# A change to a kernel

A Trainium2 kernel in raw Bass. Each change is traced through the code before it is run; then its result is given, and at the end why.

## The inputs

From the reference program:

~~~python
D_MODEL = 1024
BATCH = 1
SEQ = 512
DEPTH = 1
EPS = 1e-6
GLA_HEADS = 4
GLA_DK = 64
GLA_DV = 128
GLA_GATE_RANK = 16
GLA_TAU = 16.0
GLA_CHUNK = 64
DSA_HEADS = 8
DSA_Q_RANK = 256
DSA_KV_RANK = 128
DSA_HEAD_DIM = 64
DSA_V_DIM = 64
IDX_HEADS = 8
IDX_DIM = 32
DSA_TOPK_MAX = 256
Q_BLOCK = 128
MLSTM_HEADS = 4
MLSTM_DQK = 64
MLSTM_DV = 128
MLSTM_CONV = 4
MLSTM_CHUNK = 64
N_EXPERTS = 64
TOP_K = 6
N_GROUPS = 8
TOPK_GROUPS = 4
EXPERT_FF = 256
SHARED_FF = 256
ROUTED_SCALE = 2.5
TOKEN_BLOCK = 128
GLA_QK = GLA_HEADS * GLA_DK
GLA_V = GLA_HEADS * GLA_DV
DSA_V = DSA_HEADS * DSA_V_DIM
MLSTM_QK = MLSTM_HEADS * MLSTM_DQK
MLSTM_V = MLSTM_HEADS * MLSTM_DV
IN_SIZES = (GLA_QK, GLA_QK, GLA_V, GLA_V, GLA_GATE_RANK,
            DSA_Q_RANK, DSA_KV_RANK, IDX_DIM, IDX_HEADS,
            MLSTM_QK, MLSTM_QK, MLSTM_V, MLSTM_HEADS, MLSTM_HEADS, MLSTM_V,
            3 * D_MODEL)
N_IN = sum(IN_SIZES)
kernel_name = 'hybrid_gla_dsa_mlstm_moe'
~~~

The reference program's inputs, by name, type and shape:

~~~text
x: float32 [1, 512, 1024]
c: float32 [1, 1024]
ada_w: float32 [1, 1024, 6144]
ada_b: float32 [1, 6144]
norm_mix: float32 [1, 1024]
norm_ffn: float32 [1, 1024]
w_in: float32 [1, 1024, 6592]
gla_w_a2: float32 [1, 16, 256]
gla_b_a: float32 [1, 256]
gla_norm: float32 [1, 512]
dsa_norm_q: float32 [1, 256]
dsa_norm_kv: float32 [1, 128]
dsa_w_uq: float32 [1, 256, 8, 64]
dsa_w_uk: float32 [1, 128, 8, 64]
dsa_w_uv: float32 [1, 128, 8, 64]
dsa_w_qi: float32 [1, 256, 8, 32]
mlstm_conv: float32 [1, 4, 512]
mlstm_b_i: float32 [1, 4]
mlstm_b_f: float32 [1, 4]
mlstm_norm: float32 [1, 512]
w_up_a: float32 [1, 512, 1024]
w_up_b: float32 [1, 512, 1024]
w_up_c: float32 [1, 512, 1024]
w_o: float32 [1, 1024, 1024]
router_w: float32 [1, 1024, 64]
router_bias: float32 [1, 64]
exp_w_gate: float32 [1, 64, 1024, 256]
exp_w_up: float32 [1, 64, 1024, 256]
exp_w_down: float32 [1, 64, 256, 1024]
sh_w_gate: float32 [1, 1024, 256]
sh_w_up: float32 [1, 1024, 256]
sh_w_down: float32 [1, 256, 1024]
norm_final: float32 [1024]
~~~

## The kernel

This version passes the check below. Parts that the changes do not touch are left out, as marked.

~~~python
from contextlib import ExitStack
import numpy as np
import concourse.bass as bass
from concourse import mybir
F32 = mybir.dt.float32
F32R = mybir.dt.float32r
I32 = mybir.dt.int32
U32 = mybir.dt.uint32
ALU = mybir.AluOpType
ACT = mybir.ActivationFunctionType
AX = mybir.AxisListType.X
P = 128
# ... lines 13 to 24 left out
def tile_cols(i, n=P):
    return slice(i * n, (i + 1) * n)
def merge_steps():
    return [(m, b) for m in range(0, 8, 2) for b in range(3)]
def wo_order():
# ... lines 30 to 45 stand in the diff
        out += [(f"msA{h - 1}", "root_ready", h)] if h >= 1 else []
    out += [(f"mb{c}", "mb_ready", c + 1) for c in range(3)]
# ... lines 48 to 51 left out
    for h in range(4):
        out += [(f"bm{h}", "SW_ready", 4 * h + 4), (f"bt{h}", "floor_ready", h + 1)]
        out += [(f"scC{h}{j}", "SW_ready", 4 * h + j + 1) for j in range(4)]
# ... lines 55 to 66 stand in the diff
    for n in range(-1, 8):
        if n < 7:
# ... lines 69 to 89 left out
def hybrid_kernel(nc, a, out):
# ... lines 91 to 102 left out
    with ctx:
        sems = {}
        def sem(name):
            if name not in sems:
                sems[name] = ctx.enter_context(nc.semaphore(name))
            return sems[name]
        def sb(name, shape, dt=F32):
            return ctx.enter_context(nc.sbuf_tensor(name, shape, dt))
        def sb_two(name, shape):
            with nc.sbuf_tensor(name, shape, F32) as plain:
                pass
            parts = sb(name + "_parts", shape, F32R)
# ... lines 115 to 120 left out
        RING = 3
        ring, ringp = sb_two("ring", [P, 2 * RING, 2048])
# ... lines 123 to 128 stand in the diff
        negc = sb("negc", [P, P])
        small = sb("small", [P, T])
        prow = sb("prow", [53, P])
        par = sb("par", [P, 53])
        stat = sb("stat", [P, 16])
        epsc = sb("epsc", [P, 1])
        cs = sb("cs", [P, 8])
        c_in = sb("c_in", [P, 8])
        mod1 = sb("mod1", [P, 16])
        modcol = sb("modcol", [P, 32])
        bif = sb("bif", [4, 2])
        iota = sb("iota", [P, P])
        iota_e = iota[:, 0:E]
        wcol = sb("wcol", [P, TT, 8])
# ... lines 143 to 170 left out
        S = ra.take(2, TT, 2, P)
# ... lines 172 to 183 left out
        w_a2 = sb("w_a2", [16, 256])
# ... lines 185 to 210 left out
        wi0 = sb("wi0", [8, T])
        top8 = sb("top8", [P, 8])
# ... lines 213 to 221 left out
        rm.at = 6144
# ... lines 223 to 244 left out
        re.at = 12288
# ... lines 246 to 266 left out
        base, ntile, uend = rr.take(E), rr.take(E), rr.take(E)
        slotA = rr.take(E)
        rbias = sb("rbias", [P, E])
        wk = sb("wk", [P, TT, 8])
        slotf, sloti = sb("slotf", [P, TOPK]), sb("sloti", [P, 3, TOPK], I32)
        placef = sb("placef", [P, 2, TOPK])
        row1 = sb("row1", [P, TT, TOPK])
        LISTS = UNITS + 2
        toks, rows_y, absent = (sb(n, [P, LISTS], I32) for n in ("toks", "rows_y", "absent"))
# ... lines 276 to 278 left out
        ucolf = sb("ucolf", [E, 1])
        ucmp = sb("ucmp", [E, 96])
        uexp = sb("uexp", [1, 96], I32)
        npair = sb("npair", [1, 1], I32)
        npf = sb("npf", [1, 64])
        npg = sb("npg", [1, 1])
        iota_u = iota[0:E, 0:96]
        tok_of = [sb(f"tok_of{b}", [P, 1], I32) for b in range(2)]
        row_of = [sb(f"row_of{b}", [P, 1], I32) for b in range(2)]
        eall = sb("eall", [P, TT, 8])
# ... lines 289 to 303 left out
        def load(name, parts, last, split=True):
            n = len(loads)
            loads.append((name, [(slot_view(n, off, *shape), src) for off, shape, src in parts], last))
            if split:
                splits.append(name)
        def load_cols(name, c, last, n=256):
            load(name, [(0, (8, n), w_in[:, :, c:c + n])], last)
# ... lines 311 to 317 stand in the diff
            load_cols(f"w_va{q}", COL["va"] + 256 * q, f"va{q}3")
        for c in range(3):
            load_cond(c)
        for q in range(2):
            load_cols(f"w_ga{q}", COL["ga"] + 256 * q, f"ga{2 * q + 1}")
# ... lines 323 to 339 left out
        load("w_rt", [(0, (8, E), a["router_w"][0].rearrange("(p j) e -> p j e", j=8))], "rt3", split=False)
        load("w_shg", [(0, (8, 256), a["sh_w_gate"][0].rearrange("(p j) f -> p j f", j=8))], "sg1", split=False)
        load("w_shu", [(0, (8, 256), a["sh_w_up"][0].rearrange("(p j) f -> p j f", j=8))], "su1", split=False)
        load("w_shd", [(0, (2, D), a["sh_w_down"][0].rearrange("(p m) n -> p m n", m=2))], "sd31", split=False)
# ... lines 344 to 349 left out
        def loaded(eng, name):
            s, v = landed[name]
            eng.wait_ge(sem(f"ring_loaded{s}"), v)
        def ring_view(name, off, *shape):
            return slot_view(load_at[name], off, *shape)
# ... lines 355 to 362 left out
        def done(eng, name):
            n = number[name]
            eng.wait_ge(sem("products_done"), n + 1)
            return bank[n % BANKS]
        wsm = r0.take(8, P)
        cond0 = [r0.take(T) for _ in range(2)]
        h32 = [r0.take(T) for _ in range(2)]
        adaw = [r0.take(8, 512) for _ in range(3)]
# ... lines 371 to 373 left out
        cond = [*condA, *condC, qlT[:, 0, :], qlT[:, 1, :]]
        wki, wki_lo = sb_two("wki", [P, 8, 32])
        wki_hi = sb("wki_hi", [P, 8, 32], F32R)
# ... lines 377 to 383 left out
        def _(sp):
# ... lines 385 to 407 left out
                const(wsm[:, :, g:g + IN_SIZES[name]], w_in[:, :, COL[name]:COL[name] + IN_SIZES[name]])
            const(wki[:, :, :], w_in[:, :, COL["k_idx"]:COL["k_idx"] + 32])
# ... lines 410 to 416 stand in the diff
                if n >= RING:
                    last = loads[n - RING][2]
# ... lines 419 to 422 left out
                for dst, src in parts:
                    sp.dma_start(dst, src).then_inc(sem(f"ring_loaded{n % RING}"), 16)
# ... lines 425 to 431 stand in the diff
                    sp.dma_start(w_uv, a["dsa_w_uv"][0].rearrange("c h d -> c (h d)")).then_inc(sem("extra_loaded"), 16)
                    sp.dma_start(w_qi, a["dsa_w_qi"][0].rearrange("(k p) h d -> p k (h d)", p=P)).then_inc(sem("extra_loaded"), 16)
                if name == "wg1":
                    sp.wait_ge(sem("oTB_ready"), 4)
                    sp.dma_start(nffn, a["norm_ffn"].to_broadcast([P, D])).then_inc(sem("extra_loaded"), 16)
                    sp.dma_start(modB, a["ada_b"][0:1, 2048:6144].to_broadcast([P, 4096]).rearrange("p (a b) -> p a b", a=4)
# ... lines 438 to 448 left out
            sp.dma_start(nfin, a["norm_final"].rearrange("(o d) -> o d", o=1).to_broadcast([P, D])).then_inc(sem("extra_loaded"), 16)
# ... lines 450 to 486 left out
        def _(pool):
            g = nc.gpsimd
            chain = [0]
            def link(ins):
                chain[0] += 1
                ins.then_inc(sem("pool_chain"), 1)
                pool.wait_ge(sem("pool_chain"), chain[0])
            g.memset(wsm, 0.0).then_inc(sem("small_cleared"), 1)
            g.memset(epsc[:], EPS)
            link(g.memset(ident[:], 0.0))
# ... lines 497 to 502 stand in the diff
                                 pattern=[[1, P]], channel_multiplier=-1))
# ... lines 504 to 510 left out
            link(g.iota(level_mask[:, 0, :], pattern=[[1, P]], base=0, channel_multiplier=0))
            link(g.iota(level_mask[:, 1, :], pattern=[[0, P]], base=0, channel_multiplier=1))
# ... lines 513 to 540 stand in the diff
            g.memset(ones4, 1.0)
# ... lines 542 to 555 stand in the diff
                g.memset(row_of[b][:, :], T * TOPK)
                ins = g.memset(xg[b], 0.0)
# ... lines 558 to 589 left out
        def _(pe):
            mm = nc.tensor.matmul
            nxt = [0]
            def begin(name):
                n = nxt[0]
                assert products[n][0] == name, (products[n][0], name)
                nxt[0] += 1
                if n >= BANKS:
                    _, s, v = products[n - BANKS]
                    pe.wait_ge(sem(s), v)
                return bank[n % BANKS]
            def end(ins):
                ins.then_inc(sem("products_done"), 1)
            pe.wait_ge(sem("consts"), 1)
            pe.wait_ge(sem("consts_loaded"), NCONST[0])
            b = begin("params")
# ... lines 606 to 616 stand in the diff
                b = begin(f"xT{j}")
                for i in range(TT):
                    ins = nc.tensor.transpose(b[:, tile_cols(i)], xn[:, i, tile_cols(j)], ident[:, :])
                end(ins)
            def triple(out, n, weights, tokens, weights_left=True, name=None):
                if name:
                    split_wait(pe, name, "hi_split")
                for j in range(n):
                    for k in range(2):
                        w, t = weights(j)[0], tokens(j)[k]
                        mm(out, w if weights_left else t, t if weights_left else w, start=(j == 0 and k == 0), stop=False)
                if name:
                    split_wait(pe, name, "lo_split")
                for j in range(n):
                    w, t = weights(j)[1], tokens(j)[0]
                    ins = mm(out, w if weights_left else t, t if weights_left else w, start=False, stop=(j == n - 1))
                end(ins)
            def project(name, piece, m, hi=None, lo=None):
# ... lines 635 to 642 left out
                triple(b[:, :], 8, lambda j: (hi[:, j, tile_cols(m)], lo[:, j, tile_cols(m)]), tokens, name=piece)
            def project_rows(name, piece, i):
                b = begin(name)
                hi, lo = hi_view(piece, 8, 256), lo_view(piece, 8, 256)
                triple(b[:, 0:256], 8, lambda j: (hi[:, j, :], lo[:, j, :]),
                       lambda j: (hT_hi[:, j, tile_cols(i)], hT_lo[:, j, tile_cols(i)]), False, piece)
# ... lines 649 to 651 left out
            for f in range(2):
                b = begin(f"la{f}")
                end(mm(b[:, :], w_a2[:, tile_cols(f)], small[0:16, :], start=True, stop=True))
            for f in range(2):
                project(f"qa{f}", "w_qa", f)
            for f in range(2):
                project(f"ka{f}", "w_ka", f)
# ... lines 659 to 664 stand in the diff
                b = begin(f"kd{f}")
                for i in range(TT):
                    ins = nc.tensor.transpose(b[:, tile_cols(i)], kd[:, f, tile_cols(i)], ident[:, :])
# ... lines 668 to 670 left out
            for i in range(3):
                for f in range(2):
                    b = begin(f"st{i}{f}")
                    end(mm(b[:, 0:256], kdr[:, i, f, :], va[:, i, 256 * f:256 * f + 256], start=True, stop=True))
            for l in range(8):
# ... lines 676 to 680 left out
                for g in range(4):
                    p0, tp = 64 * (g // 2), g % 2
                    b = begin(f"scA{l}{g}")
                    for ii in range(2):
                        for f in range(2):
                            t = tile_cols(2 * tp + ii)
# ... lines 687 to 692 stand in the diff
            pe.wait_ge(sem("intra_done"), 32)
            for h in range(5):
                if h < 4:
                    b = begin(f"oA{h}")
                    for i in range(TT):
                        if i:
                            mm(b[:, tile_cols(i)], state[:, i - 1, h // 2, :], qcz[h % 2][:, h // 2, tile_cols(i)],
                               start=True, stop=False)
                        ins = mm(b[:, tile_cols(i)], va[:, i, tile_cols(h)], S[:, h % 2, i, h // 2, :],
                                 start=(i == 0), stop=True)
                    end(ins)
                if h:
                    pe.wait_ge(sem("squares_ready"), h)
                    b = begin(f"msA{h - 1}")
                    end(mm(b[:, :], ones[:, :], sqA, start=True, stop=True))
            for c in range(3):
                column_sums(f"mb{c}", 4 + c, cond[c])
# ... lines 710 to 713 left out
            for i in range(TT):
                ins = nc.tensor.transpose(b[:, 4 * i:4 * i + 4], g4[3][:, tile_cols(i)], ident[0:4, 0:4])
# ... lines 716 to 724 left out
            def mean_square(h):
                pe.wait_ge(sem("squares_ready"), h + 5)
                b = begin(f"msC{h}")
                end(mm(b[:, :], ones[:, :], sqC, start=True, stop=True))
            for h in range(4):
                p0, f = 64 * (h % 2), h // 2
                b = begin(f"bm{h}")
                end(mm(b[:, :], sel4[:, h, :], g4[4], start=True, stop=True))
                b = begin(f"bt{h}")
                end(mm(b[:, :], sel4[:, h, :], g4[5], start=True, stop=True))
                for j in range(TT):
                    b = begin(f"scC{h}{j}")
                    end(mm(b[:, P * j:T], qkc[p0:p0 + 64, 2 + f, tile_cols(j)], qkc[p0:p0 + 64, f, P * j:T],
# ... lines 738 to 748 left out
                for j in range(TT):
                    pe.wait_ge(sem("SW_ready"), 4 * h + j + 1)
                    ins = mm(b[:, P * j:T], vc[:, j, tile_cols(h)], SW[:, j, P * j:T], start=(j == 0), stop=(j == 3))
                end(ins)
                b = begin(f"den{h}")
                for j in range(TT):
# ... lines 755 to 760 stand in the diff
                ins = mm(b[:, :], ones[:, :], sqB[:, k, :], start=(k == 0), stop=(k == 1))
# ... lines 762 to 767 stand in the diff
                ins = nc.tensor.transpose(b[:, 8 * i:8 * i + 8], wi0[:, tile_cols(i)], ident[0:8, 0:8])
            end(ins)
            pe.wait_ge(sem("extra_loaded"), 64)
            b = begin("uk")
            for m in range(4):
                ins = nc.tensor.transpose(b[:, tile_cols(m)], w_uk[:, tile_cols(m)], ident[:, :])
# ... lines 774 to 776 left out
            for i in range(TT):
                ins = nc.tensor.transpose(b[:, tile_cols(i)], cn[:, 2, tile_cols(i)], ident[:, :])
            end(ins)
            for m in range(2):
                b = begin(f"qi{m}")
                for k in range(2):
                    ins = mm(b[:, :], w_qi[:, k, tile_cols(m)], cn[:, k, :], start=(k == 0), stop=(k == 1))
# ... lines 784 to 786 left out
            for i in range(1, TT):
                for h in range(8):
                    p0 = 32 * (h % 4)
# ... lines 790 to 795 stand in the diff
                    ins = mm(b[:, :], w_uq[:, k, tile_cols(m)], cn[:, k, :], start=(k == 0), stop=(k == 1))
                end(ins)
            for c in range(3, 8):
                column_sums(f"mb{c}", 4 + c, cond[c])
            pe.wait_ge(sem("ukT_ready"), 1)
            for h in range(8):
# ... lines 802 to 804 left out
                end(mm(b[:, :], ukT[p0:p0 + 64, h // 2, :], qTb[p0:p0 + 64, h // 2, :], start=True, stop=True))
            npt = 0
            for n in range(-1, 8):
                if n < 7:
                    i, g = divmod(n + 1, 2)
                    for h in range(4 * g, 4 * g + 4):
                        pe.wait_ge(sem("ql_ready"), h + 1)
                        b = begin(f"lg{i}{h}")
                        end(mm(b[:, 0:P * (i + 1)], qlT[:, h, tile_cols(i)], cn[:, 2, 0:P * (i + 1)],
# ... lines 814 to 818 left out
                for j in range(i + 1):
                    b = begin(f"pt{i}{g}{j}")
                    for h in range(4):
                        ins = nc.tensor.transpose(b[:, tile_cols(h)], Pn[:, 4 * g + h, tile_cols(j)], ident[:, :])
                    end(ins)
                b = begin(f"ol{i}{g}")
                for j in range(i + 1):
                    npt += 1
                    pe.wait_ge(sem("PT_ready"), npt)
                    ins = mm(b[:, :], ckr[:, j, :], PT[:, j, :], start=(j == 0), stop=(j == i))
                end(ins)
            pe.wait_ge(sem("ol_ready"), 8)
            for m in range(4):
                b = begin(f"ob{m}")
                for q in range(2):
                    h = 2 * m + q
                    ins = mm(b[64 * q:64 * q + 64, :], w_uv[:, 64 * h:64 * h + 64], olT[:, h, :], start=True, stop=True)
                end(ins)
            for n, (m, br) in enumerate(merge_steps()):
# ... lines 838 to 841 left out
                for r in range(2):
                    b = begin(f"up{m + r}{br}")
                    triple(b[:, :], 4, lambda j: (hi[:, j, tile_cols(r)], lo[:, j, tile_cols(r)]),
                           lambda j: (oT_hi[br][:, j, :], oT_lo[br][:, j, :]), name=f"wu{n}")
                if n < 8:
                    b = begin(f"mr{n}")
                    pe.wait_ge(sem("diag_ready"), n + 1)
                    end(mm(b[:, :], ones[:, :], cond_merge[n % 2], start=True, stop=True))
            pe.wait_ge(sem("mT_lo_ready"), 8)
            for i, q in wo_order():
                b = begin(f"wo{i}{q}")
                hi, lo = hi_view(f"wo{q}", 8, 256), lo_view(f"wo{q}", 8, 256)
                triple(b[:, 0:256], 8, lambda j: (hi[:, j, :], lo[:, j, :]),
                       lambda j: (mT_hi[:, j, tile_cols(i)], mT_lo[:, j, tile_cols(i)]), False, f"wo{q}")
            pe.wait_ge(sem("h2_ready"), TT)
            for j in range(8):
                b = begin(f"hT2{j}")
                for i in range(TT):
                    src = h2[:, i, :].rearrange("t (p j) -> t j p", j=8)[:, j, :]
                    ins = nc.tensor.transpose(b[:, tile_cols(i)], src, ident[:, :])
                end(ins)
            loaded(pe, "w_rt")
            rw = ring_view("w_rt", 0, 8, E)
            pe.wait_ge(sem("h2T_ready"), 8)
            for i in range(TT):
                b = begin(f"rt{i}")
                for j in range(8):
                    ins = mm(b[:, 0:E], hT[:, j, tile_cols(i)], rw[:, j, :], start=(j == 0), stop=(j == 7))
                end(ins)
            loaded(pe, "w_shg")
            loaded(pe, "w_shu")
            wg, wu = ring_view("w_shg", 0, 8, 256), ring_view("w_shu", 0, 8, 256)
            def shared_up(name, w, m):
                b = begin(name)
                for j in range(8):
                    ins = mm(b[:, :], w[:, j, :].rearrange("p (f m) -> p m f", m=2)[:, m, :], hT[:, j, :],
# ... lines 878 to 893 left out
            for i in range(TT):
                pe.wait_ge(sem("mall_ready"), TT)
                b = begin(f"pos{i}")
                for q in range(i + 1):
                    ins = mm(b[:, 0:E], before[:, :] if q == i else ones[:, :], mall[:, q, :],
# ... lines 899 to 901 left out
            for i in range(TT):
                pe.wait_ge(sem("place_ready"), i + 1)
                for k in range(TOPK):
                    ins = mm(b[:, 0:LISTS], is_row[i % 2][:, k, :], is_unit[i % 2][:, k, :], start=(i == 0 and k == 0),
# ... lines 906 to 908 left out
            loaded(pe, "w_shd")
            wd = ring_view("w_shd", 0, 2, D)
            pe.wait_ge(sem("actS_ready"), 2)
            for i in range(TT):
                for n in range(2):
                    b = begin(f"sd{i}{n}")
                    for m in range(2):
                        ins = mm(b[:, :], actS[:, m, tile_cols(i)], wd[:, m, 512 * n:512 * n + 512],
# ... lines 917 to 923 left out
            def turn(c, half):
                rows = xg[c].rearrange("t (p j) -> t j p", j=8)
                for q in range(4):
                    ins = nc.tensor.transpose(bank[half][:, tile_cols(q)], rows[:, 4 * half + q, :], ident[:, :])
# ... lines 928 to 931 left out
            with pe.Fori(0, pairs) as i:
                for b in range(2):
                    c, u = 1 - b, 2 * i + b
                    out_gu = bank[2][:, :].rearrange("p (g f) -> p g f", g=2)
                    for k in range(2):
# ... lines 937 to 940 left out
                        for j in range(4):
                            for x_, t in enumerate((xe_hi, xe_lo)):
                                mm(out_gu, t[b][:, tile_cols(4 * k + j)], hi[:, :, j, :],
                                   start=(k == 0 and j == 0 and x_ == 0), stop=False)
                        pe.wait_ge(sem("lo_ready"), 3 * u + k + 1)
                        for j in range(4):
                            ins = mm(out_gu, xe_hi[b][:, tile_cols(4 * k + j)], lo[:, :, j, :], start=False,
# ... lines 948 to 953 left out
                    for m in range(2):
                        ins = nc.tensor.transpose(bank[3][:, tile_cols(m)], rows[:, m, :], ident[:, :])
# ... lines 956 to 963 left out
                    for n in range(2):
                        terms = [(t[b][:, m, :], w[:, m, 512 * n:512 * n + 512]) for m in range(2)
                                 for t, w in ((ae_hi, hi), (ae_lo, hi), (ae_hi, lo))]
                        for q, (s_, w) in enumerate(terms):
                            ins = mm(bank[4 + 2 * b + n][:, :], s_, w, start=(q == 0), stop=(q == 5))
                        ins.then_inc(sem("piece_used" if n else "y_begun"), 1)
        @block.scalar
        def _(act):
            A = nc.scalar.activation
            chain = [0]
            def link(ins):
                chain[0] += 1
                ins.then_inc(sem("act_chain"), 1)
                act.wait_ge(sem("act_chain"), chain[0])
            act.wait_ge(sem("consts"), 1)
            act.wait_ge(sem("consts_loaded"), NCONST[0])
            A(cs[:, :], c_in[:, :], ACT.Silu).then_inc(sem("cs_ready"), 1)
            act.wait_ge(sem("x_loaded"), 16)
            for i in range(TT):
# ... lines 983 to 997 stand in the diff
                b = done(act, f"xT{j}")
# ... lines 999 to 1005 left out
            A(small[:, :], b[:, :], ACT.Copy).then_inc(sem("small_ready"), 1)
# ... lines 1007 to 1011 left out
            for f in range(2):
                b = done(act, f"qa{f}")
                A(qT[:, f, :], b[:, :], ACT.Copy, scale=0.125).then_inc(sem("qa_ready"), 1)
            split_hi("w_va1")
# ... lines 1016 to 1018 left out
            A(decay, arg[0], ACT.Exp).then_inc(sem("kdE_ready"), 1)
# ... lines 1020 to 1025 stand in the diff
                    act.wait_ge(sem("level_ready"), l)
# ... lines 1027 to 1034 stand in the diff
            split_hi("w_qkc0")
            split_hi("w_qkc1")
            for h in range(5):
                if h < 4:
                    b = done(act, f"oA{h}")
                    if h:
# ... lines 1041 to 1043 left out
                        A(rsA[(h - 1) % 2], b1[:, :], ACT.Sqrt, scale=1.0 / P,
                          bias=epsc[:, 0:1]).then_inc(sem("root_ready"), 1)
                    A(sqA, b[:, :], ACT.Square).then_inc(sem("squares_ready"), 1)
                else:
                    b = done(act, "msA3")
                    act.wait_ge(sem("oA_read"), 2)
                    A(rsA[1], b[:, :], ACT.Sqrt, scale=1.0 / P, bias=epsc[:, 0:1]).then_inc(sem("root_ready"), 1)
# ... lines 1051 to 1055 left out
            split_hi("w_vc0")
            split_hi("w_vc1")
# ... lines 1058 to 1060 left out
            split_hi("w_oc0")
            split_hi("w_oc1")
# ... lines 1063 to 1065 left out
            A(wki_hi[:, :, :], wki[:, :, :], ACT.Copy).then_inc(sem("wki_hi_ready"), 1)
            split_hi("w_cl0")
            def root_c(h):
# ... lines 1069 to 1071 left out
                A(rsC, b[:, :], ACT.Sqrt, scale=1.0 / P, bias=epsc[:, 0:1]).then_inc(sem("root_ready"), 1)
            for h in range(4):
# ... lines 1074 to 1089 left out
                if h == 0:
                    split_hi("w_cl1")
                    b = done(act, "kidx")
                    for q in range(4):
                        ins = A(kidxT[32 * q:32 * q + 32, :], b[0:32, :], ACT.Copy)
# ... lines 1095 to 1106 stand in the diff
                b = done(act, f"qi{m}")
                A(qiT[:, m, :], b[:, :], ACT.Copy, scale=float(32 ** -0.5)).then_inc(sem("qi_ready"), 1)
            for i in range(1, TT):
                for h in range(8):
                    n = 8 * (i - 1) + h
                    b = done(act, f"ix{i}{h}")
# ... lines 1113 to 1118 stand in the diff
            for h in range(8):
                b = done(act, f"ql{h}")
                A(qlT[:, h, :], b[:, :], ACT.Copy, scale=0.125).then_inc(sem("ql_ready"), 1)
            for n in range(-1, 8):
                for k in range(4):
# ... lines 1124 to 1132 left out
                    if n >= 0 and k <= i:
# ... lines 1134 to 1136 left out
                        A(PT[:, k, :], b[:, :], ACT.Copy).then_inc(sem("PT_ready"), 1)
                if n == 4:
                    split_hi("wg0")
                    split_hi("wu0")
            for m in range(4):
                b = done(act, f"ob{m}")
                A(oT[1][:, m, :], b[:, :], ACT.Copy).then_inc(sem("oTB_ready"), 1)
            act.wait_ge(sem("oTB_ready"), 4)
            for br in range(3):
                A(oT_hi[br], oT[br][:, :, :], ACT.Copy).then_inc(sem("oT_hi_ready"), 1)
            for n, (m, br) in enumerate(merge_steps()):
                names = (f"wg{n + 1}", f"wu{n + 1}") if n < 11 else ("wo0", "wo1")
                split_hi(names[0])
# ... lines 1150 to 1154 left out
                split_hi(names[1])
                if br == 2:
                    for r in range(2):
                        act.wait_ge(sem("mT_ready"), m + r + 1)
                        A(mT_hi[:, m + r, :], mT[:, m + r, :], ACT.Copy).then_inc(sem("mT_hi_ready"), 1)
            split_hi("wo2")
            split_hi("wo3")
# ... lines 1162 to 1165 left out
            for j in range(8):
                b = done(act, f"hT2{j}")
                A(hT[:, j, :], b[:, :], ACT.Copy).then_inc(sem("h2T_ready"), 1)
# ... lines 1169 to 1176 left out
            def weights_hi(v, c, k):
                act.wait_ge(sem(f"w_loaded{c}{k}"), v)
                A(w_hi[c][k], w_raw[c][k], ACT.Copy).then_inc(sem("hi_ready"), 1)
            def turned(u, c, half):
                act.wait_ge(sem("turned"), 2 * u + half + 4)
                A(xe_hi[c][:, 512 * half:512 * half + 512], bank[half][:, :], ACT.Copy).then_inc(sem("xe_hi_ready"), 1)
# ... lines 1183 to 1187 left out
            with act.Fori(0, pairs) as i:
                for b in range(2):
# ... lines 1190 to 1196 left out
                    A(ae_hi[b], bank[3][:, 0:FF].rearrange("p (m t) -> p m t", m=2), ACT.Copy
# ... lines 1198 to 1201 left out
                    for n in range(2):
# ... lines 1203 to 1206 left out
                        A(ys[b][:, 512 * n:512 * n + 512], bank[4 + 2 * b + n][:, :], ACT.Copy).then_inc(sem("y_read"), 1)
            def first_choice(i):
# ... lines 1209 to 1211 left out
                A(routed[i % 2], yk[i % 2][:, 0, :], ACT.Copy, scale=wk[:, i, 0:1]).then_inc(sem("first_ready"), 1)
# ... lines 1213 to 1220 left out
        def _(dve):
            v = nc.vector
            chain = [0]
            def link(ins):
                chain[0] += 1
                ins.then_inc(sem("dve_chain"), 1)
                dve.wait_ge(sem("dve_chain"), chain[0])
# ... lines 1228 to 1238 left out
            b = done(dve, "params")
            v.tensor_copy(par[:, :], b[:, 0:53]).then_inc(sem("params_ready"), 1)
# ... lines 1241 to 1262 stand in the diff
            def split_lo(name):
                n = size_of(name)
# ... lines 1265 to 1276 stand in the diff
                v.tensor_tensor(mod1[:, d0:d0 + 4], b[:, 0:4], par[:, 8 + 4 * c:12 + 4 * c], ALU.add
                                ).then_inc(sem("mc_ready"), 1)
            dve.wait_ge(sem("mc_ready"), 4)
# ... lines 1280 to 1288 left out
            split_lo("w_qa")
            split_lo("w_ka")
# ... lines 1291 to 1308 left out
            split_lo("w_va0")
            split_lo("w_va1")
            c8 = cum.rearrange("p f (i t) -> p (f i) t", t=P)
            a8 = arg[0].rearrange("p f (i t) -> p (f i) t", t=P)
            v.tensor_tensor(a8, c8[:, :, P - 1:P].to_broadcast([P, 8, P]), c8, ALU.subtract).then_inc(sem("kdarg_ready"), 1)
# ... lines 1314 to 1326 left out
            def level_arg(l):
# ... lines 1328 to 1330 left out
                ref = cv[:, :, h - 1:h].to_broadcast([P, 1024 // (2 * h), h])
# ... lines 1332 to 1335 left out
            def level_mul(l):
                h = (P // 2) >> l
                dve.wait_ge(sem("E_ready"), l + 1)
                if l >= 2:
                    dve.wait_ge(sem("products_done"), number[f"scA{l - 2}3"] + 1)
                def halves(t):
                    return t.rearrange("p f t -> p (f t)").rearrange("p (n b) -> p n b", b=2 * h)
                v.tensor_tensor(halves(kE[l % 2])[:, :, 0:h], halves(kT)[:, :, 0:h], halves(decay)[:, :, 0:h], ALU.mult)
                v.tensor_tensor(halves(qE[l % 2])[:, :, h:2 * h], halves(qT)[:, :, h:2 * h],
                                halves(decay)[:, :, h:2 * h], ALU.mult).then_inc(sem("level_ready"), 1)
            def level_merge(l):
                m = level_mask[:, l:l + 1, :].to_broadcast([P, 4, P])
                for g in range(4):
                    b = done(dve, f"scA{l}{g}")
                    if l:
                        dve.wait_ge(sem("intra_done"), 4 * (l - 1) + g + 1)
                    tp = g % 2
                    v.copy_predicated(S[:, g // 2, 2 * tp:2 * tp + 2, :, :].rearrange("p i f t -> p (i f) t"), m,
                                      b[:, :].rearrange("p (n t) -> p n t", t=P)).then_inc(sem("intra_done"), 1)
            level_arg(0)
            for i in range(3):
                for f in range(2):
                    b = done(dve, f"st{i}{f}")
                    for p in range(2):
                        r = slice(64 * p, 64 * p + 64)
                        if i == 0:
                            ins = v.tensor_copy(state[r, i, f, :], b[r, tile_cols(p)])
                        else:
                            ins = v.scalar_tensor_tensor(out=state[r, i, f, :], in0=state[r, i - 1, f, :],
                                                         scalar=ecum[r, f, P * i + P - 1:P * i + P],
                                                         in1=b[r, tile_cols(p)], op0=ALU.mult, op1=ALU.add)
                    ins.then_inc(sem("state_ready"), 1)
                dve.wait_ge(sem("state_ready"), 2 * i + 2)
            for l in range(7):
                level_mul(l)
                if l < 6:
# ... lines 1372 to 1379 stand in the diff
            split_lo("w_qkc1")
            dve.wait_ge(sem("outgate_ready"), 4)
            for h in range(4):
                dve.wait_ge(sem("root_ready"), h + 1)
# ... lines 1384 to 1407 left out
            for f in range(4):
# ... lines 1409 to 1419 left out
                if f >= 2:
                    split_lo(f"w_vc{f - 2}")
            b = done(dve, "uT")
            v.tensor_copy(ucol, b[:, 0:16].rearrange("p (i h) -> p i h", i=TT)).then_inc(sem("u_ready"), 1)
            for q in range(2):
# ... lines 1425 to 1427 left out
                split_lo(f"w_oc{q}")
# ... lines 1429 to 1431 left out
            split_lo("w_cl0")
# ... lines 1433 to 1435 left out
            def finish_c(h):
                dve.wait_ge(sem("root_ready"), h + 5)
# ... lines 1438 to 1488 left out
            for n in range(2):
                dve.wait_ge(sem("root_ready"), n + 9)
# ... lines 1491 to 1499 left out
            for i in range(1, TT):
                N = P * (i + 1)
                for h in range(8):
                    n = 8 * (i - 1) + h
                    dve.wait_ge(sem("relu_ready"), n + 1)
# ... lines 1505 to 1802 left out
~~~

## The check

Each version is built for the chip and then run in the instruction-level simulator with its race detector on. The run must end, and the outputs must be finite and agree with the reference within bounds. A version can fail by a data race, a semaphore race, a deadlock, NaN or inf, wrong values, a read of memory that it has not written, or a refusal by the build. The simulator fills memory that was never written with NaN and refuses most reads of bytes that still belong to an earlier tile.

## Change 1, to the kernel above

~~~diff
--- before.py
+++ after.py
@@ -30,16 +30,20 @@
     return [(i, q) for q in range(2) for i in range(4)] + [(i, q) for i in range(4) for q in (2, 3)]
 def product_order():
     out = [("params", "params_ready", 1)]
-    out += [(f"mc{c}", "mc_ready", c + 1) for c in range(4)]
+    for c in range(4):
+        out += [(f"pa{c}", "cond_ready", c + 1), (f"mc{c}", "mc_ready", c + 1)]
     out += [(f"xT{j}", "hT_ready", j + 1) for j in range(8)]
     out += [("small", "small_ready", 1)]
     out += [(f"la{f}", "z_ready", f + 1) for f in range(2)]
     out += [(f"qa{f}", "qa_ready", f + 1) for f in range(2)]
     out += [(f"ka{f}", "ka_ready", f + 1) for f in range(2)]
     out += [(f"va{q}{i}", "v_ready", 4 * q + i + 1) for q in range(2) for i in range(4)]
+    out += [("pb0", "cond_ready", 5)]
     out += [(f"kd{f}", "kdr_ready", f + 1) for f in range(2)]
     out += [(f"st{i}{f}", "state_ready", 2 * i + f + 1) for i in range(3) for f in range(2)]
-    out += [(f"scA{l}{g}", "intra_done", 4 * l + g + 1) for l in range(8) for g in range(4)]
+    for l in range(8):
+        out += [(f"scA{l}{g}", "intra_done", 4 * l + g + 1) for g in range(4)]
+        out += [(f"pb{l}", "cond_ready", 5 + l)] if l in (1, 2) else []
     out += [(f"ga{m}", "outgate_ready", m + 1) for m in range(4)]
     for h in range(5):
         out += [(f"oA{h}", "oA_read", h + 1)] if h < 4 else []
@@ -55,12 +59,14 @@
         out += [(f"msC{h - 1}", "root_ready", h + 4)] if h else []
         out += [(f"cl{h - 1}", "craw_ready", h) if h else ("kidx", "kidx_ready", 1)]
         out += [(f"num{h}", "hC_ready", h + 1), (f"den{h}", "den_read", h + 1)]
-    out += [("msC3", "root_ready", 8)]
-    out += [("msq", "root_ready", 9), ("mskv", "root_ready", 10)]
+    out += [("msC3", "root_ready", 8), ("pb3", "cond_ready", 8)]
+    out += [("msq", "root_ready", 9), ("mskv", "root_ready", 10), ("pb4", "cond_ready", 9)]
     out += [("wi", "wcol_ready", 1), ("uk", "ukT_ready", 1)]
     out += [("ckr", "ckr_ready", 1)]
     out += [(f"qi{m}", "qi_ready", m + 1) for m in range(2)]
-    out += [(f"ix{i}{h}", "relu_ready", 8 * (i - 1) + h + 1) for i in range(1, 4) for h in range(8)]
+    for i in range(1, 4):
+        out += [(f"ix{i}{h}", "relu_ready", 8 * (i - 1) + h + 1) for h in range(8)]
+        out += [(f"pb{4 + i}", "cond_ready", 9 + i)]
     out += [(f"q{m}", "q_ready", m + 1) for m in range(4)]
     out += [(f"mb{c}", "mb_ready", c + 1) for c in range(3, 8)]
     out += [(f"ql{h}", "ql_ready", h + 1) for h in range(8)]
@@ -123,6 +129,7 @@
         arena, arenap = sb_two("arena", [P, 22528])
         ident = sb("ident", [P, P])
         ones = sb("ones", [P, P])
+        groups = sb("groups", [P, P])
         causal = sb("causal", [P, P])
         before = sb("before", [P, P])
         future = sb("future", [P, P], I32)
@@ -311,7 +318,7 @@
         def load_cond(c):
             for h in range(2):
                 load(f"adr{c}{h}", [(0, (4, 512), ada[:, 4 * h:4 * h + 4, 2048 + 512 * c:2560 + 512 * c])],
-                     ("further_ready", 1 + 2 * c + h), split=False)
+                     f"pb{c}", split=False)
         load_cols("w_qa", COL["qa"], "qa1")
         load_cols("w_ka", COL["ka"], "ka1")
         for q in range(2):
@@ -410,7 +417,7 @@
             const(rbias[:, :], a["router_bias"].to_broadcast([P, E]))
             for c in range(4):
                 if c == 3:
-                    done(sp, "mc0")
+                    done(sp, "pa0")
                 sp.dma_start(adaw[c % 3], ada[:, :, 512 * c:512 * c + 512]).then_inc(sem(f"ada_loaded{c % 3}"), 16)
             def ring_load(n):
                 name, parts, last = loads[n]
@@ -425,7 +432,7 @@
             n = 0
             while n < len(loads):
                 name = loads[n][0]
-                if name == "adr60":
+                if name == "adr50":
                     sp.wait_ge(sem("oTC_ready"), 4)
                     sp.dma_start(w_uq, a["dsa_w_uq"][0].rearrange("(k p) h d -> p k (h d)", p=P)).then_inc(sem("extra_loaded"), 16)
                     sp.dma_start(w_uk, a["dsa_w_uk"][0].rearrange("c h d -> c (h d)")).then_inc(sem("extra_loaded"), 16)
@@ -497,6 +504,9 @@
             link(g.affine_select(out=ident[:], in_=ident[:], compare_op=ALU.not_equal, fill=1.0, base=0,
                                  pattern=[[-1, P]], channel_multiplier=1))
             link(g.memset(ones[:], 1.0))
+            link(g.memset(groups[:], 0.0))
+            for q in range(4):
+                link(g.memset(groups[32 * q:32 * q + 1], 1.0))
             link(g.affine_select(out=causal[:], in_=ones[:], compare_op=ALU.is_ge, fill=0.0, base=0,
                                  pattern=[[1, P]], channel_multiplier=-1))
             link(g.affine_select(out=before[:], in_=ones[:], compare_op=ALU.is_gt, fill=0.0, base=0,
@@ -513,28 +523,11 @@
             link(g.memset(resets, 1.0))
             link(g.memset(resets.rearrange("p (i t) -> p i t", i=TT)[:, :, 0:1], 0.0))
             g.memset(stat[:], 0.0).then_inc(sem("consts"), 1)
-            def further_condition(c):
-                for h in range(2):
-                    loaded(pool, f"adr{c}{h}")
-                    w = ring_view(f"adr{c}{h}", 0, 4, 512)
-                    weights = cs[:, 4 * h:4 * h + 4].rearrange("p (j o) -> p j o", o=1).to_broadcast([P, 4, 512])
-                    link(g.tensor_tensor(w, w, weights, ALU.mult))
-                    link(g.tensor_tensor(w[:, 0:2, :], w[:, 0:2, :], w[:, 2:4, :], ALU.add))
-                    if h == 0:
-                        ins = g.tensor_tensor(cond[c], w[:, 0, :], w[:, 1, :], ALU.add)
-                    else:
-                        link(g.tensor_tensor(w[:, 0, :], w[:, 0, :], w[:, 1, :], ALU.add))
-                        ins = g.tensor_tensor(cond[c], cond[c], w[:, 0, :], ALU.add)
-                    ins.then_inc(sem("further_ready"), 1)
-                    pool.wait_ge(sem("further_ready"), 2 * c + h + 1)
             pool.wait_ge(sem("hT_ready"), 8)
             pool.wait_ge(sem("small_ready"), 1)
             for t in (qE[0], qE[1], kE[0], kE[1], qcz[0], qcz[1], S):
                 ins = g.memset(t, 0.0)
             ins.then_inc(sem("cleared"), 1)
-            pool.wait_ge(sem("cs_ready"), 1)
-            for c in range(3):
-                further_condition(c)
             pool.wait_ge(sem("oTA_ready"), 4)
             pool.wait_ge(sem("mb_ready"), 3)
             g.memset(raw, 0.0)
@@ -542,14 +535,10 @@
             link(g.memset(sel4, 0.0))
             g.affine_select(out=sel4, in_=sel4, compare_op=ALU.not_equal, fill=1.0, base=0,
                             pattern=[[-1, 4], [0, P]], channel_multiplier=1).then_inc(sem("cleared"), 1)
-            for c in range(3, 6):
-                further_condition(c)
             pool.wait_ge(sem("oTC_ready"), 4)
             g.iota(distv, pattern=[[1, 896]], base=-384, channel_multiplier=-1,
                    allow_small_or_imprecise_dtypes=True)
             g.memset(Dm, NEG_MASK).then_inc(sem("cleared"), 1)
-            for c in range(6, 8):
-                further_condition(c)
             pool.wait_ge(sem("x2_ready"), 4)
             pool.wait_ge(sem("lists_ready"), 1)
             for b in range(2):
@@ -606,11 +595,28 @@
             end(nc.tensor.transpose(b[:, 0:53], prow[0:53, :], ident[0:53, 0:53]))
             def column_sums(name, c, sums):
                 b = begin(name)
-                pe.wait_ge(sem("cond_ready" if c < 4 else "further_ready"), 2 * (c % 4 if c < 4 else c - 4) + 2)
+                pe.wait_ge(sem("cond_ready"), c + 1)
                 for m in range(4):
-                    ins = mm(b[:, m:m + 1], sums[:, tile_cols(m)], ones[:, 0:1], start=True, stop=True)
+                    ins = mm(b[:, m:m + 1], sums[:, tile_cols(m)], groups[:, 0:1], start=True, stop=True)
                 end(ins)
+            def condition(name, halves):
+                b = begin(name)
+                for h in range(2):
+                    w = halves(h)
+                    for q in range(4):
+                        k = 4 * h + q
+                        ins = mm(b[32 * q:32 * q + 32, :], cs[:, k:k + 1].to_broadcast([P, 32]), w[:, q, :],
+                                 start=(h == 0), stop=(h == 1))
+                end(ins)
+            def further_condition(c):
+                def halves(h):
+                    loaded(pe, f"adr{c}{h}")
+                    return ring_view(f"adr{c}{h}", 0, 4, 512)
+                condition(f"pb{c}", halves)
+            pe.wait_ge(sem("cs_ready"), 1)
             for c in range(4):
+                pe.wait_ge(sem(f"ada_loaded{c % 3}"), 32 if c == 3 else 16)
+                condition(f"pa{c}", lambda h: adaw[c % 3][:, 4 * h:4 * h + 4, :])
                 column_sums(f"mc{c}", c, cond0[c % 2])
             for j in range(8):
                 pe.wait_ge(sem("xn_ready"), TT)
@@ -659,6 +665,7 @@
             for q in range(2):
                 for i in range(TT):
                     project_rows(f"va{q}{i}", f"w_va{q}", i)
+            further_condition(0)
             pe.wait_ge(sem("kd_ready"), 1)
             kd = decay
             for f in range(2):
@@ -687,6 +694,8 @@
                             ins = mm(b[:, tile_cols(2 * ii + f)], ksrc[p0:p0 + 64, f, t], qsrc[p0:p0 + 64, f, t],
                                      start=True, stop=True)
                     end(ins)
+                if l in (1, 2):
+                    further_condition(l)
             for m in range(4):
                 project(f"ga{m}", f"w_ga{m // 2}", m % 2)
             pe.wait_ge(sem("state_ready"), 6)
@@ -755,6 +764,7 @@
                     ins = mm(b[:, P * j:T], ones[:, :], SW[:, j, P * j:T], start=(j == 0), stop=(j == 3))
                 end(ins)
             mean_square(3)
+            further_condition(3)
             pe.wait_ge(sem("squares_ready"), 11)
             b = begin("msq")
             for k in range(2):
@@ -762,6 +772,7 @@
             end(ins)
             b = begin("mskv")
             end(mm(b[:, :], ones[:, :], sqB[:, 2, :], start=True, stop=True))
+            further_condition(4)
             pe.wait_ge(sem("wi0_ready"), 1)
             b = begin("wi")
             for i in range(TT):
@@ -790,6 +801,7 @@
                     b = begin(f"ix{i}{h}")
                     end(mm(b[:, 0:P * (i + 1)], qiT[p0:p0 + 32, h // 4, tile_cols(i)],
                            kidxT[p0:p0 + 32, 0:P * (i + 1)], start=True, stop=True))
+                further_condition(4 + i)
             for m in range(4):
                 b = begin(f"q{m}")
                 for k in range(2):
@@ -983,15 +995,25 @@
                 link(A(junk, x[:, i, :], ACT.Square, accum_out=stat[:, i:i + 1]))
             A(stat[:, 4:8], stat[:, 0:4], ACT.Sqrt, scale=1.0 / D, bias=epsc[:, 0:1]).then_inc(sem("rms_ready"), 1)
             act.wait_ge(sem("rstd_ready"), 1)
+            def keep_condition(name, out):
+                b = done(act, name)
+                A(out, b[:, :], ACT.Copy).then_inc(sem("cond_ready"), 1)
             for i in range(TT):
                 A(xn[:, i, :], x[:, i, :], ACT.Copy, scale=stat[:, 8 + i:9 + i]).then_inc(sem("xn_ready"), 1)
+            for c in range(3):
+                if c >= 2:
+                    done(act, f"mc{c - 2}")
+                keep_condition(f"pa{c}", cond0[c % 2])
             def split_hi(name):
                 loaded(act, name)
                 n = size_of(name)
                 A(hi_view(name, 1, n), ring_view(name, 0, 1, n), ACT.Copy).then_inc(sem("hi_split"), 1)
             act.wait_ge(sem("consts_loaded"), NCONST[0])
             A(wsm_hi, wsm, ACT.Copy).then_inc(sem("wsm_hi_ready"), 1)
-            for name in ("w_qa", "w_ka", "w_va0"):
+            split_hi("w_qa")
+            done(act, "mc1")
+            keep_condition("pa3", cond0[1])
+            for name in ("w_ka", "w_va0"):
                 split_hi(name)
             act.wait_ge(sem("mod1_ready"), 1)
             for j in range(8):
@@ -1020,6 +1042,7 @@
             for f in range(2):
                 b = done(act, f"kd{f}")
                 A(kdr[:, :, f, :], b[:, :].rearrange("p (i k) -> p i k", i=TT), ACT.Copy).then_inc(sem("kdr_ready"), 1)
+            keep_condition("pb0", cond[0])
             for l in range(7):
                 act.wait_ge(sem("arg_ready"), l + 1)
                 if l:
@@ -1027,8 +1050,10 @@
                 else:
                     act.wait_ge(sem("products_done"), number["kd1"] + 1)
                 A(decay, arg[l % 2], ACT.Exp).then_inc(sem("E_ready"), 1)
-                if l in (2, 3):
-                    split_hi(f"w_ga{l - 2}")
+                if l in (3, 4):
+                    keep_condition(f"pb{l - 2}", cond[l - 2])
+                if l in (4, 5):
+                    split_hi(f"w_ga{l - 4}")
             for m in range(4):
                 b = done(act, f"ga{m}")
                 A(sga[:, m, :], b[:, :], ACT.Silu).then_inc(sem("outgate_ready"), 1)
@@ -1095,12 +1120,14 @@
                     ins.then_inc(sem("kidx_ready"), 1)
             root_c(3)
             act.wait_ge(sem("oTC_ready"), 4)
+            keep_condition("pb3", cond[3])
             for n in range(3):
                 act.wait_ge(sem("craw_ready"), n + 1)
                 A(sqB[:, n, :], craw[:, n, :], ACT.Square).then_inc(sem("squares_ready"), 1)
             for n, name in enumerate(("msq", "mskv")):
                 b = done(act, name)
                 A(rsB[:, n, :], b[:, :], ACT.Sqrt, scale=1.0 / (256, 128)[n], bias=epsc[:, 0:1]).then_inc(sem("root_ready"), 1)
+            keep_condition("pb4", cond[4])
             b = done(act, "ckr")
             A(ckr, b[:, :].rearrange("p (i k) -> p i k", i=TT), ACT.Copy).then_inc(sem("ckr_ready"), 1)
             for m in range(2):
@@ -1113,6 +1140,7 @@
                     if n >= 2:
                         act.wait_ge(sem("relu_used"), n - 1)
                     A(rl[n % 2][:, 0:P * (i + 1)], b[:, 0:P * (i + 1)], ACT.Relu).then_inc(sem("relu_ready"), 1)
+                keep_condition(f"pb{4 + i}", cond[4 + i])
             for m in range(4):
                 b = done(act, f"q{m}")
                 A(qTb[:, m, :], b[:, :], ACT.Copy).then_inc(sem("q_ready"), 1)
@@ -1241,22 +1269,6 @@
             dve.wait_ge(sem("params_ready"), 1)
             dve.wait_ge(sem("rms_ready"), 1)
             v.reciprocal(stat[:, 8:12], stat[:, 4:8]).then_inc(sem("rstd_ready"), 1)
-            def condition(halves, out):
-                for h in range(2):
-                    w = halves(h)
-                    for j in range(4):
-                        k = 4 * h + j
-                        if k == 0:
-                            ins = v.tensor_scalar(out, w[:, 0, :], cs[:, 0:1], None, ALU.mult)
-                        else:
-                            ins = v.scalar_tensor_tensor(out=out, in0=w[:, j, :], scalar=cs[:, k:k + 1], in1=out,
-                                                         op0=ALU.mult, op1=ALU.add)
-                        if j < 3:
-                            link(ins)
-                    cond_count[0] += 1
-                    ins.then_inc(sem("cond_ready"), 1)
-                    dve.wait_ge(sem("cond_ready"), cond_count[0])
-            cond_count = [0]
             def further_columns(c):
                 b = done(dve, f"mb{c}")
                 v.tensor_copy(modcol[:, 4 * c:4 * c + 4], b[:, 0:4]).then_inc(sem("mb_ready"), 1)
@@ -1265,12 +1277,6 @@
                 split_wait(dve, name, "hi_split")
                 v.tensor_tensor(lo_view(name, 1, n), ring_view(name, 0, 1, n), hi_view(name, 1, n).bitcast(F32),
                                 ALU.subtract).then_inc(sem("lo_split"), 1)
-            dve.wait_ge(sem("cs_ready"), 1)
-            for c in range(4):
-                dve.wait_ge(sem(f"ada_loaded{c % 3}"), 32 if c == 3 else 16)
-                if c >= 2:
-                    done(dve, f"mc{c - 2}")
-                condition(lambda h: adaw[c % 3][:, 4 * h:4 * h + 4, :], cond0[c % 2])
             for c in range(4):
                 b = done(dve, f"mc{c}")
                 d0 = (8, 12, 0, 4)[c]
@@ -1372,8 +1378,8 @@
                     level_arg(l + 1)
                 if l:
                     level_merge(l - 1)
-                if l in (4, 5):
-                    split_lo(f"w_ga{l - 4}")
+                if l in (5, 6):
+                    split_lo(f"w_ga{l - 5}")
             level_merge(6)
             level_merge(7)
             split_lo("w_qkc0")
~~~

### Trace

1. Hunks in order.
 - `product_order`: adds `pa0..3` and `pb0..7`, all read under `cond_ready`, targets 1 to 12.
 - `groups`: new [P, P] F32 buffer, 512 bytes a partition.
 - `load_cond`: the slot release becomes `pb{c}`.
 - SP: the `adaw[0]` reload waits `pa0`; the `extra_loaded` group moves from `adr60` to `adr50`.
 - Pool: fills `groups`; `further_condition` and `further_ready` go.
 - PE: `condition`, `further_condition`, and `column_sums` against `groups`.
 - ACT: `keep_condition` at twelve places; `w_ga` splits move two levels later.
 - DVE: `condition` goes; `w_ga` low splits move one level later.

2. Arithmetic of `condition`. For each h and q it issues `mm(b[32*q:32*q+32, :], cs[:, k:k+1].to_broadcast([P, 32]), w[:, q, :], start=(h == 0), stop=(h == 1))` with k = 4h+q. Row 32q+r of the bank receives the sum over p of cs[p,q]·w[p,q,n] + cs[p,4+q]·w[p,4+q,n]. All 32 rows of a quadrant are equal. `groups` is 1 at rows 0, 32, 64, 96 only, so `column_sums` adds one row per quadrant: all eight k, each once. The old route summed per-partition products against `ones`. The totals match apart from rounding.

3. Do the four open groups in one bank clear one another? The order is h=0 for q=0..3, then h=1 for q=0..3. Per the Trainium skill's PSUM page, a first matmul clears the bank only in the quadrants it writes, and groups in different quadrants are independent. M is exactly 32, so no quadrant is half covered. The start for q=1 leaves the bits of q=0 set, and h=1 accumulates.

4. Operand legality. The stationary operand is [128, 32] F32 with an inner step of 0; its partitions come from dim 0. The moving operand is [128, 512] F32, one bank of output. Output starts are 0, 32, 64, 96, which the TensorE page lists as column tiles. All four use the same row tile, so the row-tile collision rule does not bite. The builder's own opinion of a zero step in weights is not printed; nothing shown forbids it. ACT copies a [128, 512] PSUM bank to SBUF, legal, and all 128 rows have been written.

5. `groups` before its first read. `link(g.memset(groups[:], 0.0))`, then four linked row memsets at starts 0, 32, 64, 96. `link` waits each time, so zeroing is finished before a one is written. `consts` is raised later, and PE has `pe.wait_ge(sem("consts"), 1)` ahead of everything. Closed there.

6. First products by number: params 0, pa0 1, mc0 2, pa1 3, mc1 4, pa2 5, mc2 6, pa3 7, mc3 8. PE's emission order agrees. BANKS is not printed; with 8, mc3 waits `params_ready` and xT0 waits `cond_ready` 1. `cs` is guarded by `pe.wait_ge(sem("cs_ready"), 1)`. ACT runs pa0→cond0[0] (1), pa1→cond0[1] (2), then `done mc0`, pa2→cond0[0] (3), then the w_qa split, `done mc1`, pa3→cond0[1] (4). mc0 reads after `cond_ready` 1 and mc1 after 2, so each overwrite is ordered after its reader.

 Can it cycle? pa3 needs `ada_loaded0` = 32, whose DMA waits only pa0. w_qa follows on SP and is independent of pa3. DVE's mod1 needs mc3, which needs pa3; ACT reaches pa3 before `mod1_ready`. No cycle. pa0 done also means PE has read `adaw[0]`, so the DMA may overwrite it; earlier the DVE read it.

7. `cond_ready` targets: pa gives 1..4, pb0 5, pb1 6, pb2 7, pb3 8, pb4 9, pb5..7 10..12. `column_sums` waits c+1 with c = 4+index: mb0 waits 5, mb7 waits 12. ACT is the only incrementer and is in order. They agree.

8. Ring for the first three conditions: w_qa 0, w_ka 1, w_va0 2, w_va1 3, adr00 4, adr01 5, adr10 6, adr11 7, adr20 8, adr21 9, w_ga0 10, w_ga1 11. Each n waits for the release of n-3. adr00 waits ka1, adr01 va03, adr10 va13, adr11 and adr20 pb0, adr21 and w_ga0 pb1, w_ga1 pb2. pb1 needs adr11, hence pb0; pb2 needs adr21, hence pb1. Every release precedes its dependant in product order.

9. The level loop, where ACT, PE and DVE could lock. With banks of 8, numbering from scA00 = 0: scA1 4–7, pb1 8, scA2 9–12, pb2 13, scA3 14–17, scA4 18–21. scA32 (16) reuses pb1's bank and waits `cond_ready` 6; scA43 (21) waits 7. ACT reads pb1 in iteration l=3 after `E_ready` 4. That iteration needs `arg_ready` 4, from DVE's l=2, whose `level_mul(2)` needs only scA03. pb1 itself needs scA13, after `level_ready` 2. ACT reads pb2 at l=4 after `E_ready` 5; DVE's l=3 needs scA13. pb2 needs scA23 only. Then `split_hi("w_ga0")` at l=4 needs pb1's release, and w_ga1 at l=5 needs pb2. DVE takes low splits at l=5 and 6, after `E_ready` 6 and 7, and ACT's l=5 needs `arg_ready` 6 from DVE's l=4. No loop closes. Split order is unchanged: qa, ka, va0, va1, ga0, ga1.

10. pb0: ACT keeps it after kd0 and kd1. PE's st21 is eight products later and waits `cond_ready` 5; ACT needs only kd1 for that. Fine.

11. Later conditions. pb3 follows msC3. ACT takes it after `root_c(3)` and `oTC_ready` 4, then writes sqB, on which PE's msq waits. pb4 follows mskv and precedes wi; ACT reads it after both roots and before ckr. PE's uk needs `extra_loaded` 64. SP issues those at adr50, behind `oTC_ready` 4, which does not need uk. If the conditions follow w_cl consecutively, adr41 waits pb3, adr51 and adr60 pb4, adr61 and adr70 pb5, adr71 pb6: again all forward. The order around w_cl lies in lines 323 to 339, left out; adr30 placed ahead of w_cl would be dangerous, since cl comes before pb3, but nothing printed puts it there.

12. Where the results land. `cond[6]` and `cond[7]` are `qlT[:, 0, :]` and `qlT[:, 1, :]`. ACT writes them after ix2 and ix3; mb6 and mb7 read them; ql0 and ql1 overwrite only after `done(act, "ql0")`. PE matmuls complete in program order, so mb is finished by then. All the new writes fall after the point from which Pool was allowed to write, and before the same readers.

13. Removed waits. Pool's memsets keep `oTA_ready` 4 with `mb_ready` 3, then `oTC_ready` 4. They may run sooner, but behind the same gates. `further_ready` has no incrementer left; every printed use is gone, and left-out lines cannot be inspected. DVE's old `cond_ready` increments are removed, so the semaphore has one source.

14. Weighing. No printed line yields a fault. The riskiest new access is ACT's overwrite of `cond0` while PE may read it, closed by `done(act, f"mc{c - 2}")` and `done(act, "mc1")`. The remaining risk is the unseen load order, which would be a hang, then a refusal over the broadcast weights. The forecast is a pass.

Verdict before the run: it passes the check (chance of passing: 80 in 100).

### Result

The version passed the check. It also gave the right result on a Trainium2 chip.

## Why change 1 passed

A near version failed with a data race:

~~~text
RaceCondition: Serialization hazard (Pool instruction with Q7 core 0 writing SBUF partitions 32-47 then Pool instruction with Q7 core 2 writing SBUF partitions 32-47): the earlier instruction is Pool instruction #13 and engine Pool is only synchronized with Pool instructions through #11 when the current instruction issues; two Q7 cores both reading, or both writing, the same 16 SBUF partitions at the same time can corrupt data and hang the Pool engine (seen on trn2 hardware). Make the Pool engine wait for the earlier instruction's completion before it issues the current one.
Earlier instruction:
[cut]
~~~

From that version to this one:

~~~diff
--- before.py
+++ after.py
@@ -507,5 +507,5 @@
             link(g.memset(groups[:], 0.0))
             for q in range(4):
-                g.memset(groups[32 * q:32 * q + 1], 1.0)
+                link(g.memset(groups[32 * q:32 * q + 1], 1.0))
             link(g.affine_select(out=causal[:], in_=ones[:], compare_op=ALU.is_ge, fill=0.0, base=0,
                                  pattern=[[1, P]], channel_multiplier=-1))
~~~

The easiest place to break was filling `groups`. The settled core rule counts a Pool instruction's Q7 cores from the operand's start partition, so `g.memset(groups[32 * q:32 * q + 1], 1.0)` at q=1 puts core 0 on partition 32. A full-height instruction starting at partition 0 serves partitions 32-47 with core 2. The message gives the deciding rule: two cores writing the same 16 partitions need the earlier instruction completed, even if the buffers differ. The GPSIMD page adds that consecutive Pool instructions are no barrier between cores.

The near version dropped `link` from the four row memsets. Its message names core 0, then core 2, both writing partitions 32-47. The likely pair is the q=1 memset and the next full-height write, the `affine_select` into `causal`. Here `link` follows each memset with a `pool_chain` wait, so that write issues only after all four finish. The linked zero fill likewise protects the row memsets at partitions 32, 64 and 96.

The rest holds: `groups` picks one of 32 equal rows per quadrant, so the eight k terms count once each. The `start` flags act in separate quadrants. `cond_ready`, raised by ACT alone in the printed lines, reaches 12.

The trace in hindsight. The forecast was right, but step 5 closed the Pool memsets by data order alone ("zeroing is finished before a one is written"). It never asked which core writes partition 32, so the hazard of the near version was missed; step 14 ranked `cond0` first.

False words: step 1, "`keep_condition` at twelve places": there are seven call lines, run twelve times. Step 9, "`level_mul(2)` needs only scA03": it also waits `E_ready` 3. Step 9, "pb2 needs scA23 only": it also needs `adr20`, `adr21` and its bank freed.

Step 11's order around `w_cl` and step 12's buffer overlaps rested on left-out lines. The pass settles the doubts over hangs and the zero-step weights for this build; the chip's right result agrees.

To carry over. When a change adds Pool instructions on a slice that starts away from partition 0, work out which Q7 core serves each 16-partition group, and check that a completion wait or an explicit drain stands between them and any other Pool instruction in which another core also reads, or also writes, the same group (both reading, or both writing), even in another buffer.
